# A change to a kernel

A Trainium2 kernel in Tile for eight cores. Each change is traced through the code before it is run; then its result is given, and at the end why.

## The inputs

From the reference program:

~~~python
D_MODEL = 1024
BATCH = 1
SEQ = 256
DEPTH = 2
GRID_W = 64
CTX_LEN = 256
HEAD_DIM = 64
ATTN_WIDTH = D_MODEL // 2
RET_WIDTH = D_MODEL // 4
POOL_WIDTH = D_MODEL // 4
ATTN_Q_HEADS = ATTN_WIDTH // HEAD_DIM
ATTN_KV_HEADS = 2
ATTN_GROUP = ATTN_Q_HEADS // ATTN_KV_HEADS
KV_WIDTH = ATTN_KV_HEADS * HEAD_DIM
RET_HEADS = RET_WIDTH // HEAD_DIM
POOL_WINDOWS = (2, 4, 8, 16)
POOL_GROUP = POOL_WIDTH // len(POOL_WINDOWS)
MIX_WIDTH = ATTN_WIDTH + RET_WIDTH + POOL_WIDTH
IN_WIDTH = ATTN_WIDTH + 2 * KV_WIDTH + 4 * RET_WIDTH + POOL_WIDTH
Q_BLOCK = 128
RET_CHUNK = 128
ROPE_THETA = 10000.0
D_FF = ((8 * D_MODEL // 3 + 127) // 128) * 128
N_EXPERTS = 8
TOP_K = 2
N_DENSE = (DEPTH + 1) // 2
N_MOE = DEPTH // 2
NORM_EPS = 1e-6
kernel_name = 'hybrid_attn_retention_pool_moe_dit'
_drawn_inputs = setup_float32
def setup_float32(seed: int = 0) -> dict:
    key = jax.random.key(0)
    ks = jax.random.split(key, 26)
    nrm = lambda k, shape, s: jax.random.normal(k, shape, jnp.float32) * s
    base_gamma = 1.0 - 2.0 ** (-5.0 - jnp.arange(RET_HEADS, dtype=jnp.float32))
    base_logit = jnp.log(base_gamma) - jnp.log1p(-base_gamma)
    return {
        'x': nrm(ks[0], (BATCH, SEQ, D_MODEL), 1.0),
        'c': nrm(ks[1], (BATCH, D_MODEL), 1.0),
        'ctx': nrm(ks[2], (BATCH, CTX_LEN, D_MODEL), 1.0),
        'c_ctx': nrm(ks[3], (D_MODEL,), 1.0),
        'w_mod': nrm(ks[4], (DEPTH, D_MODEL, 6 * D_MODEL), 0.5 * D_MODEL ** -0.5),
        'b_mod': nrm(ks[5], (DEPTH, 6 * D_MODEL), 0.02),
        'norm_pre_mix': 1.0 + nrm(ks[6], (DEPTH, D_MODEL), 0.05),
        'norm_post_mix': 1.0 + nrm(ks[7], (DEPTH, D_MODEL), 0.05),
        'norm_pre_ffn': 1.0 + nrm(ks[8], (DEPTH, D_MODEL), 0.05),
        'norm_post_ffn': 1.0 + nrm(ks[9], (DEPTH, D_MODEL), 0.05),
        'w_in': nrm(ks[10], (DEPTH, D_MODEL, IN_WIDTH), D_MODEL ** -0.5),
        'w_out': nrm(ks[11], (DEPTH, MIX_WIDTH, D_MODEL), MIX_WIDTH ** -0.5),
        'q_norm': 1.0 + nrm(ks[12], (DEPTH, HEAD_DIM), 0.05),
        'k_norm': 1.0 + nrm(ks[13], (DEPTH, HEAD_DIM), 0.05),
        'ret_decay_logit': jnp.broadcast_to(base_logit, (DEPTH, 2, RET_HEADS)) + nrm(ks[14], (DEPTH, 2, RET_HEADS), 0.1),
        'pool_w': nrm(ks[15], (DEPTH, len(POOL_WINDOWS), POOL_GROUP, POOL_GROUP), POOL_GROUP ** -0.5),
        'pool_scale': 1.0 + nrm(ks[16], (DEPTH, POOL_WIDTH), 0.05),
        'ffn_w1': nrm(ks[17], (N_DENSE, D_MODEL, D_FF), D_MODEL ** -0.5),
        'ffn_w3': nrm(ks[18], (N_DENSE, D_MODEL, D_FF), D_MODEL ** -0.5),
        'ffn_w2': nrm(ks[19], (N_DENSE, D_FF, D_MODEL), D_FF ** -0.5),
        'moe_router': nrm(ks[20], (N_MOE, D_MODEL, N_EXPERTS), D_MODEL ** -0.5),
        'moe_w1': nrm(ks[21], (N_MOE, N_EXPERTS, D_MODEL, D_FF), D_MODEL ** -0.5),
        'moe_w3': nrm(ks[22], (N_MOE, N_EXPERTS, D_MODEL, D_FF), D_MODEL ** -0.5),
        'moe_w2': nrm(ks[23], (N_MOE, N_EXPERTS, D_FF, D_MODEL), D_FF ** -0.5),
    }
def setup_float32(seed=0):
    import zlib
    import numpy as np
    out = dict(_drawn_inputs(seed))
    spreads = {}
    factors = {'q_norm': 7.82, 'k_norm': 8.0}
    for name, (base, spread) in spreads.items():
        noise = np.random.default_rng([zlib.crc32(name.encode()), seed]).standard_normal(out[name].shape)
        drawn = base * np.exp(spread * noise) if base else spread * noise
        out[name] = __import__('jax').numpy.asarray(drawn.astype(out[name].dtype))
    for name, factor in factors.items():
        out[name] = (out[name] * factor).astype(out[name].dtype)
    return out
def setup_inputs():
    return {k: jnp.asarray(v).astype(jnp.bfloat16) for k, v in setup_float32(0).items()}
~~~

## The kernel

This version passes the check below. Parts that the changes do not touch are left out, as marked.

~~~python
import numpy as np
from concourse import bass, mybir
F32 = mybir.dt.float32
F16 = mybir.dt.float16
BF = mybir.dt.bfloat16
ACT = mybir.ActivationFunctionType
ALU = mybir.AluOpType
AX = mybir.AxisListType
EPS = 1e-6
NF = 11
def dbg(nc, name, ap):
    pass
def input_shard_spec():
    c8 = ("core_a", "core_b", "hbm")
    return {
        "ffn_w1": (None, None, c8),
        "ffn_w3": (None, None, c8),
        "ffn_w2": (None, c8, None),
        "moe_w1": (None, ("core_a", "core_b"), None, "hbm"),
        "moe_w3": (None, ("core_a", "core_b"), None, "hbm"),
        "moe_w2": (None, ("core_a", "core_b"), "hbm", None),
    }
def host_tables():
    tok = np.arange(256)
    inv = 10000.0 ** (-np.arange(16, dtype=np.float64) / 16)
    ang = np.stack([(tok // 64)[:, None] * inv, (tok % 64)[:, None] * inv], axis=1)
    cos = np.repeat(np.cos(ang)[:, :, None, :], 2, axis=2)
    sin = np.stack([-np.sin(ang), np.sin(ang)], axis=2)
    cos = cos.reshape(2, 128, 64).transpose(1, 0, 2)
    sin = sin.reshape(2, 128, 64).transpose(1, 0, 2)
    rope = np.stack([cos, sin], axis=1).astype(np.float32).reshape(128, 256)
    amat = np.zeros((4, 256, 256))
    for g, w in enumerate((2, 4, 8, 16)):
        lo = np.clip(tok - w // 2, 0, 256)
        hi = np.clip(tok + w // 2, 0, 256)
        for t in range(256):
            amat[g, lo[t]:hi[t], t] += 1.0 / (hi[t] - lo[t])
            amat[g, t, t] -= 1.0
    amat = amat.reshape(4, 2, 128, 256).transpose(0, 2, 1, 3).reshape(4, 128, 512).astype(np.float16)
    core = np.zeros((8, 32), np.float32)
    for i in range(8):
        core[i, 0] = i % 2
        core[i, 1] = 1 - i % 2
        core[i, 2 + i // 2 * 2] = 1.0
        core[i, 10 + i // 2 * 2 + 1] = 1.0
        core[i, 18:26] = np.arange(8)
    f16 = np.zeros((128, 512), np.float16)
    f16[:, 0:128] = np.eye(128)
    f16[:, 128:256] = np.triu(np.ones((128, 128)), 1)
    f16[:, 256:512] = np.arange(256)[None, :]
    return rope, amat, core, f16
def kernel(tc, ins, outs):
    nc = tc.nc
    out = outs[0]
    rope_h, amat_h, core_h, f16_h = host_tables()
    rope_d = nc.inline_tensor(rope_h, name="rope_tab")
    amat_d = nc.inline_tensor(amat_h, name="pool_tab")
    core_d = nc.inline_tensor(core_h, name="core_tab")
    f16_d = nc.inline_tensor(f16_h, name="f16_tab")
    fin_d = nc.dram_tensor("fin_gather", [256, 1024], BF)
    pid = nc.sync.partition_id()
    r_id = pid // 2
    kv_id = pid // 4
    from contextlib import ExitStack
    with ExitStack() as es:
        main = es.enter_context(tc.sbuf_pool(name="main", bufs=1))
        ps = es.enter_context(tc.psum_pool(name="ps", bufs=1))
        _n = [0]
        def T(pool, shape, dt, name, **kw):
            _n[0] += 1
            return pool.tile(shape, dt, name=f"{name}_{_n[0]}", tag=kw.pop("tag", f"{name}_{_n[0]}"), **kw)
        def PB1(shape, dt=F32):
            _n[0] += 1
            return ps.tile(shape, dt, name=f"pb1_{_n[0]}", tag="b1", bufs=4)
        def PB2(shape, dt=F32):
            _n[0] += 1
            return ps.tile(shape, dt, name=f"pb2_{_n[0]}", tag="b2", bufs=2)
# ... lines 78 to 86 left out
        def W(slot, shape, dt, name):
            _n[0] += 1
            n = int(np.prod(shape[1:]))
            t = main.tile([128, 2816], dt, name=f"{name}_{_n[0]}", tag=f"W{slot}")
            v = t[:, 0:n]
            if len(shape) == 3:
                v = v.rearrange("p (a b) -> p a b", a=shape[1])
            return v
        def mw_load(slot, which, c):
            t = W(slot, [128, 2816], BF, which)
            if which != "moe_w2":
                nc.sync.dma_start(out=t.rearrange("p (e n) -> p e n", e=2),
                                  in_=ins[which][0, :, c * 128:(c + 1) * 128, :].rearrange("e p n -> p e n"))
                return t
            w2 = ins["moe_w2"][0, c // 4, :, :].rearrange("(f p) n -> p f n", p=128)
            c = c % 4
            lo, hi = c * 2816, (c + 1) * 2816
            while lo < hi:
                f, o = divmod(lo, 1024)
                if o == 0 and hi - lo >= 2048:
                    n = (hi - lo) // 1024
                    nc.sync.dma_start(
                        out=t[:, lo - c * 2816:lo - c * 2816 + n * 1024].rearrange("p (f n) -> p f n", n=1024), in_=w2[:, f:f + n, :])
                    lo += n * 1024
                else:
                    n = min(1024 - o, hi - lo)
                    nc.sync.dma_start(out=t[:, lo - c * 2816:lo - c * 2816 + n], in_=w2[:, f, o:o + n])
                    lo += n
            return t
        mw1, mw3, mw2 = {}, {}, {}
        cc = es.enter_context(
            tc.collective(
                replica_groups=[list(range(8))],
                shared_outs=[bufA[:], bufB[:], mixR[0][:], mixR[1][:], modA[:], modB[:], fin_d[:, :]],
                sems=10,
            )
        )
        _s = [0]
        def exchange(dst, src, acq, **kw):
            sem = cc.sems[_s[0]]
            _s[0] += 1
            inc = cc.remote_dma_broadcast_einops(dst, src, remote_sem=sem, **kw)
            cc.wait_inc(sem, inc, acquire=[acq])
        f16t = T(main, [128, 512], F16, "f16t")
        idh = f16t[:, 0:128]
        triu = f16t[:, 128:256]
        iota = f16t[:, 256:512]
# ... lines 134 to 136 left out
        corev = T(main, [128, 32], F32, "corev")
        ropet = T(main, [128, 2, 2, 64], F32, "ropet")
        amat = T(main, [128, 2, 256], F16, "amat")
        early_cm = tc.sbuf_pool(name="early", bufs=1)
        early = early_cm.__enter__()
        crow = T(early, [16, 128], BF, "crow")
        nc.sync.dma_start(out=crow[0:8, :], in_=ins["c_ctx"][:].rearrange("(k p) -> k p", p=128))
        nc.sync.dma_start(out=crow[8:16, :], in_=ins["c"][0, :].rearrange("(k p) -> k p", p=128))
        wmA = W(0, [128, 8, 256], BF, "wmA")
# ... lines 146 to 148 left out
        xt = []
        for t in range(4):
# ... lines 151 to 153 left out
            xt.append(x_)
        nc.gpsimd.dma_start(out=f16t[:], in_=f16_d[:, :])
        brow = T(early, [12, 128], BF, "brow")
        nc.sync.dma_start(out=brow[0:2, :], in_=ins["b_mod"][0, bass.ds(pid * 256, 256)].rearrange("(k p) -> k p", p=128))
        nc.sync.dma_start(
            out=brow[2:6, :], in_=ins["b_mod"][0, bass.ds(pid * 512 + 2048, 512)].rearrange("(k p) -> k p", p=128)
        )
        nc.sync.dma_start(out=brow[6:12, :], in_=ins["b_mod"][1, bass.ds(pid * 768, 768)].rearrange("(k p) -> k p", p=128))
        grow = T(early, [64, 128], BF, "grow")
        for n, key in enumerate(("norm_pre_mix", "norm_post_mix", "norm_pre_ffn", "norm_post_ffn")):
            nc.gpsimd.dma_start(out=grow[16 * n:16 * n + 16, :], in_=ins[key][:, :].rearrange("l (k p) -> (l k) p", p=128))
        nc.sync.dma_start(out=corev[:], in_=core_d[bass.ds(pid, 1), :].to_broadcast([128, 32]))
        COLS = [("q", 0, pid * 64), ("rq", 64, 768 + r_id * 64), ("rg", 128, 1536 + r_id * 64), ("pool", 192, 1792 + r_id * 64),
                ("k", 256, 512 + kv_id * 64), ("v", 320, 640 + kv_id * 64), ("rk", 384, 1024 + r_id * 64), ("rv", 448, 1280 + r_id * 64)]
        def load_win(slot, l):
            ws = [W(slot + h, [128, 4, 512], BF, "win") for h in range(2)]
            for h in range(2):
                for _, o, src in COLS:
                    nc.sync.dma_start(
                        out=ws[h][:, :, o:o + 64],
                        in_=ins["w_in"][l, h * 512:h * 512 + 512, bass.ds(src, 64)].rearrange("(k p) n -> p k n", p=128))
            return [ws[k // 4][:, k % 4, :] for k in range(8)]
        win = [load_win(1, 0), None]
        xo = T(early, [64, 1024], BF, "xo")
        nc.sync.dma_start(out=xo[0:32, :], in_=ins["ctx"][0, bass.ds(pid * 32, 32), :])
        nc.sync.dma_start(out=xo[32:64, :], in_=ins["x"][0, bass.ds(pid * 32, 32), :])
        nc.scalar.dma_start(out=ropet[:], in_=rope_d[:, :])
        nc.sync.dma_start(out=amat[:], in_=amat_d[bass.ds(r_id, 1), :, :].rearrange("g p n -> p (g n)"))
        lgr = T(main, [128, 2, 2], F32, "lgr")
        lgb = T(main, [128, 4], BF, "lgb")
        nc.sync.dma_start(
            out=lgb[:], in_=ins["ret_decay_logit"][:, :, bass.ds(r_id, 1)].rearrange("l d o -> o (l d)").to_broadcast([128, 4])
        )
        gqkb = T(main, [128, 2, 2, 64], BF, "gqkb")
        for l in range(2):
            nc.scalar.dma_start(out=gqkb[:, l, 0, :], in_=ins["q_norm"][l:l + 1, :].to_broadcast([128, 64]))
            nc.scalar.dma_start(out=gqkb[:, l, 1, :], in_=ins["k_norm"][l:l + 1, :].to_broadcast([128, 64]))
        poolw = T(main, [64, 2, 64], BF, "poolw")
        pscale = T(main, [128, 2], BF, "pscale")
# ... lines 193 to 195 left out
        for l in range(2):
            nc.sync.dma_start(out=pscale[64:128, l:l + 1], in_=ins["pool_scale"][l, bass.ds(r_id * 64, 64)].unsqueeze(1))
# ... lines 198 to 206 left out
        def load_wout(slot, l):
            ws = [W(slot, [128, 2, 1024], BF, "wout"), W(slot + 1, [128, 2, 1024], BF, "wout"), W(slot + 2, [128, 2, 1024], BF, "wout"),
                  T(main, [128, 2, 1024], BF, "wout", tag="wout3")[:]]
            for h in range(4):
                nc.scalar.dma_start(out=ws[h][0:64, :, :], in_=ins["w_out"][l, h * 128:h * 128 + 128, :].rearrange("(r p) n -> p r n", p=64))
                for o in range(2):
                    nc.scalar.dma_start(out=ws[h][64:128, o, :], in_=ins["w_out"][l, 512 + o * 256 + h * 64:576 + o * 256 + h * 64, :])
            return [ws[r // 2][:, r % 2, :] for r in range(8)]
        wout = [load_wout(11, 0), None]
        fw1 = W(14, [128, 8, 352], BF, "fw1")
        fw3 = W(15, [128, 8, 352], BF, "fw3")
        fw2a = W(16, [128, 2, 1024], BF, "fw2")
        fw2b = W(17, [128, 1, 1024], BF, "fw2")
        nc.scalar.dma_start(out=fw1, in_=ins["ffn_w1"][0, :, :].rearrange("(k p) n -> p k n", p=128))
        nc.scalar.dma_start(out=fw3, in_=ins["ffn_w3"][0, :, :].rearrange("(k p) n -> p k n", p=128))
        nc.scalar.dma_start(out=fw2a, in_=ins["ffn_w2"][0, 0:256, :].rearrange("(k p) n -> p k n", p=128))
        nc.scalar.dma_start(out=fw2b[0:96, 0, :], in_=ins["ffn_w2"][0, 256:352, :])
        fw2 = [fw2a[:, 0, :], fw2a[:, 1, :], fw2b[:, 0, :]]
        win[1] = load_win(18, 1)
        rout = T(main, [128, 8, 8], BF, "rout")
        nc.scalar.dma_start(out=rout[:], in_=ins["moe_router"][0, :, :].rearrange("(k p) n -> p k n", p=128))
        mw1[0] = mw_load(23, "moe_w1", 0)
# ... lines 229 to 231 left out
        lx = T(main, [128, 4], F32, "lx")
        la = T(main, [128, 4], F32, "la")
        nc.vector.tensor_copy(lx[:], lgb[:])
        nc.vector.tensor_scalar(la[:], lx[:], -1.0, None, ALU.mult)
        nc.vector.tensor_tensor(la[:], la[:], lx[:], ALU.min)
        nc.scalar.activation(la[:], la[:], ACT.Exp)
        nc.scalar.activation(la[:], la[:], ACT.Ln, bias=1.0)
        lgf = lgr[:].rearrange("p a b -> p (a b)")
        nc.vector.tensor_scalar(lx[:], lx[:], 0.0, None, ALU.min)
        nc.vector.tensor_tensor(lgf, lx[:], la[:], ALU.subtract)
        lg256 = T(main, [128, 4], F32, "lg256")
        lgneg = T(main, [128, 4], F32, "lgneg")
        nc.vector.tensor_scalar(lg256[:], lgf, 256.0, None, ALU.mult)
        nc.vector.tensor_scalar(lgneg[:], lgf, -1.0, None, ALU.mult)
        dmat = T(early, [128, 2, 256], F16, "dmat")
        dpos = T(early, [128, 512], F16, "dpos")
        dneg = T(early, [128, 512], F16, "dneg")
        mpos = T(early, [128, 512], F16, "mpos")
        mneg = T(early, [128, 512], F16, "mneg")
        nc.gpsimd.iota(dmat[:], pattern=[[-128, 2], [1, 256]], base=0, channel_multiplier=-1, allow_small_or_imprecise_dtypes=True)
        df = dmat[:].rearrange("p a b -> p (a b)")
        nc.gpsimd.tensor_scalar(dpos[:], df, 0.0, None, ALU.max)
        nc.gpsimd.tensor_scalar(dneg[:], df, -1.0, 0.0, ALU.mult, ALU.max)
        nc.gpsimd.tensor_scalar(mpos[:], df, 0.0, 0.125, ALU.is_ge, ALU.mult)
        nc.gpsimd.tensor_scalar(mneg[:], df, 0.0, 0.125, ALU.is_le, ALU.mult)
        DM, XM = [], []
        for l in range(2):
            dm = T(main, [128, 2, 256], F16, "dm")
            xm = T(main, [128, 2, 256], F16, "xm")
            ta = T(early, [128, 512], F32, "mta", tag="mta")
            tb = T(early, [128, 512], F32, "mtb", tag="mtb")
            f, b = 2 * l, 2 * l + 1
            nc.scalar.activation(ta[:], dpos[:], ACT.Exp, scale=lgf[:, f:f + 1])
            nc.scalar.activation(tb[:], dneg[:], ACT.Exp, scale=lgf[:, b:b + 1])
            nc.gpsimd.tensor_tensor(ta[:], ta[:], mpos[:], ALU.mult)
            nc.gpsimd.tensor_tensor(tb[:], tb[:], mneg[:], ALU.mult)
            nc.gpsimd.tensor_tensor(dm[:].rearrange("p a b -> p (a b)"), ta[:], tb[:], ALU.add)
            tx = T(early, [128, 512], F32, "mtx", tag="mta")
            ty = T(early, [128, 512], F32, "mty", tag="mtb")
            nc.scalar.activation(tx[:], df, ACT.Exp, scale=lgf[:, f:f + 1], bias=lg256[:, f:f + 1])
            nc.scalar.activation(ty[:], df, ACT.Exp, scale=lgneg[:, b:b + 1], bias=lg256[:, b:b + 1])
            nc.gpsimd.tensor_tensor(tx[:], tx[:], ty[:], ALU.add)
            nc.gpsimd.tensor_scalar(xm[:].rearrange("p a b -> p (a b)"), tx[:], 0.125, None, ALU.mult)
            DM.append(dm)
            XM.append(xm)
        CG, SG, GQ = [], [], []
        for l in range(2):
            gq = T(main, [128, 2, 64], F32, "gq")
            gs = T(early, [128, 2, 2, 2, 16], F32, "gs")
            cg = T(main, [128, 2, 2, 64], F32, "cg")
            sg = T(main, [128, 2, 2, 64], F32, "sg")
            nc.gpsimd.tensor_copy(gq[:], gqkb[:, l, :, :])
            gv = gqkb[:, l, :, :].rearrange("p s (b h w) -> p (s b) h w", b=2, h=2)
            gsv = gs[:].rearrange("p s b h w -> p (s b) h w")
            nc.gpsimd.tensor_copy(gsv[:, :, 0, :], gv[:, :, 1, :])
            nc.gpsimd.tensor_copy(gsv[:, :, 1, :], gv[:, :, 0, :])
            for t in range(2):
                nc.gpsimd.tensor_tensor(cg[:, t, :, :], gq[:], ropet[:, 0, t, :].unsqueeze(1).to_broadcast([128, 2, 64]), ALU.mult)
                nc.gpsimd.tensor_tensor(
                    sg[:, t, :, :], gs[:].rearrange("p s b h w -> p s (b h w)"),
                    ropet[:, 1, t, :].unsqueeze(1).to_broadcast([128, 2, 64]), ALU.mult)
            CG.append(cg)
            SG.append(sg)
            GQ.append(gq)
        psc = T(main, [128, 2], F32, "psc")
        nc.vector.tensor_scalar(psc[64:128, :], pscale[64:128, :], corev[64:128, 0:1], None, ALU.mult)
        crf = T(early, [16, 128], F32, "crf")
        cre = T(early, [16, 128], F32, "cre")
        crh = T(early, [16, 128], F16, "crh")
        nc.vector.tensor_copy(crf[:], crow[:])
        nc.scalar.activation(cre[:], crf[:], ACT.Exp, scale=-1.0)
        nc.vector.tensor_scalar(cre[:], cre[:], 1.0, None, ALU.add)
        nc.vector.reciprocal(cre[:], cre[:])
        nc.vector.tensor_tensor(crh[:], crf[:], cre[:], ALU.mult)
        pt = PB1([128, 16], F16)
        nc.tensor.transpose(pt[:], crh[:], idh[0:16, 0:16])
# ... lines 308 to 314 left out
        def mod_blocks(w, dst, nb, b0):
            pm = PB1([128, nb, 2])
            for j in range(nb):
                for k in range(8):
                    nc.tensor.matmul(pm[:, j, :], w[k][:, j * 128:(j + 1) * 128], cTv[:, k, :], start=(k == 0), stop=(k == 7))
            nc.vector.tensor_tensor(dst, pm[:], bT[:, b0:b0 + nb].unsqueeze(2).to_broadcast([128, nb, 2]), ALU.add)
# ... lines 321 to 328 left out
        def gain(n, l):
            return gT[:, n, l, :].unsqueeze(2).to_broadcast([128, 8, 2])
        mAv = modA[:].rearrange("p r (j v) -> p (r j) v", v=2)
        def scale_of(sc, n, l):
            a = T(main, [128, 8, 2], F32, "scale")
            nc.vector.scalar_tensor_tensor(a[:], sc, 1.0, gain(n, l), ALU.add, ALU.mult)
            return a[:]
        preA = {0: scale_of(mAv[:, 8:16, :], 0, 0)}
        preB = {0: mAv[:, 0:8, :]}
        ss = T(early, [128, 4], F32, "ss")
        rs = T(early, [128, 4], F32, "rs")
        xT = [W(3, [128, 8, 256], F16, "xT"), W(4, [128, 8, 256], F16, "xT")]
# ... lines 341 to 358 left out
        hT = [W(5, [128, 8, 256], F16, "hT"), W(6, [128, 8, 256], F16, "hT")]
        for v in range(2):
            for k in range(8):
                nc.vector.tensor_scalar(hT[v][:, k, :], xT[v][:, k, :], preA[0][:, k, v:v + 1], preB[0][:, k, v:v + 1], ALU.mult, ALU.add)
        mw1[2] = mw_load(3, "moe_w1", 2)
        mw1[3] = mw_load(4, "moe_w1", 3)
        pt = PB1([128, 8, 64], BF)
# ... lines 366 to 379 left out
        def gate_of(g, n, l):
            a = T(main, [128, 8, 2], F32, "gate")
            nc.vector.tensor_tensor(a[:], g, gain(n, l), ALU.mult)
            return a[:]
# ... lines 384 to 387 left out
        preA[1] = scale_of(mod1[:, 1, :, :], 0, 1)
        preB[1] = mod1[:, 0, :, :]
        def mixers(l, lhs, pool):
# ... lines 391 to 394 left out
            for pair in (0, 1):
# ... lines 396 to 403 left out
                qv = pj[:].rearrange("p t (s c) -> p t s c", s=2)[:, :, s0:2, 0:64]
# ... lines 405 to 407 left out
                else:
                    nc.scalar.activation(pr_[:, :, 256:448], pj[:, :, 320:512], ACT.Copy)
# ... lines 410 to 432 left out
                for t in range(2):
                    sl = slice(t * 128, t * 128 + 128)
                    if full:
                        nc.tensor.transpose(pq[:, 0, sl], q_[:, t, 0, :], idh)
                        nc.tensor.transpose(pq[:, 2, sl], pr_[:, t, 0:64], idh)
                    nc.tensor.transpose(pq[:, 1, sl], q_[:, t, 1, :], idh)
                    nc.tensor.transpose(pq[:, 3, sl], pr_[:, t, 320:384], idh)
# ... lines 440 to 458 left out
            for pair in ((0, 1) if both else (1,)):
# ... lines 460 to 462 left out
                for i in range(2):
# ... lines 464 to 469 left out
                    P_ = T(pool, [128, nk * 128], F16, "P", tag=f"P{pair}", bufs=2)
                    nc.scalar.activation(P_[:], psc_[:], ACT.Exp, scale=0.125, bias=nb[:, c:c + 1], accum_out=zz[:, c:c + 1])
                    nc.vector.reciprocal(rz[:, c:c + 1], zz[:, c:c + 1])
                    D_ = T(pool, [128, 128], F16, "D", tag="D", bufs=2)
# ... lines 474 to 485 left out
                for kb in range(nk):
                    nc.tensor.matmul(pvo[:, pair, :], pr[kb // 2][:, kb % 2, 256:320], PTs[:, kb, :], start=(kb == 0), stop=(kb == nk - 1))
# ... lines 488 to 490 left out
            for pair in range(v0, 2):
                for kb in range(2):
                    nc.tensor.matmul(pm[:, pair, :], pr[pair][:, kb, 128:192], amat[:, kb, :], start=(kb == 0), stop=(kb == 1))
# ... lines 494 to 499 left out
            SM = {}
            for (kp, qp) in ((0, 0), (0, 1), (1, 1)) if both else ((0, 1), (1, 1)):
# ... lines 502 to 505 left out
                nc.vector.tensor_tensor(sm[:], pS[:], (DM if kp == qp else XM)[l][:], ALU.mult)
                SM[kp, qp] = sm
            po = PB1([128, 4, 64])
            for qp in range(v0, 2):
                for i in range(2):
                    blocks = [(kp, kb) for kp in range(qp + 1) for kb in range(2)]
                    for n, (kp, kb) in enumerate(blocks):
                        nc.tensor.matmul(po[:, qp * 2 + i, :], SM[kp, qp][:, kb, i * 128:i * 128 + 128], pr[kp][:, kb, 384:448],
# ... lines 514 to 529 left out
            for pair in range(v0, 2):
                gsl = sgt[:, 2 * pair:2 * pair + 2, :]
                gin = pr[pair][:, :, 64:128]
                nc.scalar.activation(gsl, gin, ACT.Exp, scale=-1.0)
                nc.gpsimd.tensor_scalar(gsl, gsl, 1.0, None, ALU.add)
                nc.vector.reciprocal(gsl, gsl)
# ... lines 536 to 546 left out
            return pay[:].rearrange("p s v t -> p s (v t)")
        def rstd_fm(src, nt, pool):
            sq = T(pool, [128, 8, nt], BF, "fsq", tag="fsq")
            nc.scalar.activation(sq[:], src, ACT.Square)
            pss = PB1([128, nt])
            for m in range(8):
                nc.tensor.matmul(pss[:], onesb[:], sq[:, m, :], start=(m == 0), stop=(m == 7))
            r = T(pool, [128, nt], F32, "frs", tag="frs", bufs=2)
            nc.scalar.activation(r[:], pss[:], ACT.Ln, scale=1.0 / 1024, bias=EPS)
            nc.scalar.activation(r[:], r[:], ACT.Exp, scale=-0.5)
            return r[:].unsqueeze(1).to_broadcast([128, 8, nt])
        def residual(res, y, G, nt, pool):
            nv = nt // 32
            r = rstd_fm(y, nt, pool)
            t = T(pool, [128, 8, nt], F32, "rt", tag="rt")
            nc.vector.tensor_tensor(t[:], y, r, ALU.mult)
            for v in range(nv):
                tv = t[:, :, v * 32:v * 32 + 32]
                nc.vector.tensor_tensor(tv, tv, G[:, :, v + 2 - nv:v + 3 - nv].to_broadcast([128, 8, 32]), ALU.mult)
            nc.vector.tensor_tensor(res, res, t[:], ALU.add)
        def prenorm(res, A, B, nt, pool):
            nv = nt // 32
            r = rstd_fm(res, nt, pool)
            t = T(pool, [128, 8, nt], F32, "rt", tag="rt")
            h = T(pool, [128, 8, nt], F16, "hp", tag="hp")
            nc.vector.tensor_tensor(t[:], res, r, ALU.mult)
            for v in range(nv):
                tv = t[:, :, v * 32:v * 32 + 32]
                nc.vector.tensor_tensor(tv, tv, A[:, :, v + 2 - nv:v + 3 - nv].to_broadcast([128, 8, 32]), ALU.mult)
                nc.vector.tensor_tensor(h[:, :, v * 32:v * 32 + 32], tv, B[:, :, v + 2 - nv:v + 3 - nv].to_broadcast([128, 8, 32]), ALU.add)
            return h
        def outproj(l, nt):
            pmx = PB1([128, 8, nt])
            for m in range(8):
                for r in range(8):
                    nc.tensor.matmul(pmx[:, m, :], wout[l][r][:, m * 128:(m + 1) * 128], mixR[l][:, r, :], start=(r == 0), stop=(r == 7))
            return pmx
        phase = tc.sbuf_pool(name="ph1", bufs=1, reuse_waits="tile")
        early = phase.__enter__()
# ... lines 586 to 590 left out
        early = phase.__enter__()
# ... lines 592 to 599 left out
        g = T(early, [128, 3, 512], BF, "g")
        FT = [(0, 128), (128, 128), (256, 96)]
# ... lines 602 to 612 left out
        part = T(early, [128, 8, 8, 64], BF, "part")
# ... lines 614 to 622 left out
        py = PB1([128, 8, 64])
# ... lines 624 to 706 left out
        sl_ = main.tile([128, 2, 1024], F16, name="sel", tag="wout3")
# ... lines 708 to 716 left out
        for e in range(2):
# ... lines 718 to 736 left out
        psT = PB1([128, 2, 2, 256], F16)
# ... lines 738 to 783 left out
        py = PB1([128, 8, 32])
# ... lines 785 to 798 left out
~~~

## The check

Each version is built for the chip and then run in the instruction-level simulator with its race detector on. The run must end, and the outputs must be finite and agree with the reference within bounds. A version can fail by a data race, a semaphore race, a deadlock, NaN or inf, wrong values, a read of memory that it has not written, or a refusal by the build. The simulator fills memory that was never written with NaN and refuses most reads of bytes that still belong to an earlier tile. Tile gives a tile its slot at its first write; tiles of one tag take their slots in the order in which the code first writes them, while other ready work may be reordered; a deadlock over slots is found when the kernel is built. The race detector takes semaphore waits and drains, with what follows from them, as order. Queue order serves between TensorE's matmuls and transposes, except in the row-tile case below; on another engine it does not order a compute instruction's write after an earlier compute instruction's read, whatever the distance. It also counts as data races, when nothing orders them, two engines on one PSUM bank and 32-partition quadrant, reads included; two matmuls from different row tiles of one tiling mode into one bank and quadrant; and two Pool instructions in which different Q7 cores both read or both write the same 16 partitions, the cores being counted from each operand's start partition. A wait on an engine's compute instruction covers its earlier compute instructions. Most reads of SBUF or PSUM bytes last written under another tensor's name are refused, padding included.

## Change 1, to the kernel above

~~~diff
--- before.py
+++ after.py
@@ -48,15 +48,19 @@
     f16[:, 0:128] = np.eye(128)
     f16[:, 128:256] = np.triu(np.ones((128, 128)), 1)
     f16[:, 256:512] = np.arange(256)[None, :]
-    return rope, amat, core, f16
+    d = tok[None, :] - tok[:, None]
+    rt = np.stack([np.maximum(d, 0), np.maximum(-d, 0), 0.125 * (d >= 0), 0.125 * (d <= 0), d])
+    rt = rt.reshape(5, 2, 128, 256).transpose(2, 0, 1, 3).reshape(128, 2560).astype(np.float16)
+    return rope, amat, core, f16, rt
 def kernel(tc, ins, outs):
     nc = tc.nc
     out = outs[0]
-    rope_h, amat_h, core_h, f16_h = host_tables()
+    rope_h, amat_h, core_h, f16_h, ret_h = host_tables()
     rope_d = nc.inline_tensor(rope_h, name="rope_tab")
     amat_d = nc.inline_tensor(amat_h, name="pool_tab")
     core_d = nc.inline_tensor(core_h, name="core_tab")
     f16_d = nc.inline_tensor(f16_h, name="f16_tab")
+    ret_d = nc.inline_tensor(ret_h, name="ret_tab")
     fin_d = nc.dram_tensor("fin_gather", [256, 1024], BF)
     pid = nc.sync.partition_id()
     r_id = pid // 2
@@ -139,6 +143,7 @@
         amat = T(main, [128, 2, 256], F16, "amat")
         early_cm = tc.sbuf_pool(name="early", bufs=1)
         early = early_cm.__enter__()
+        nc.scalar.preload_act_table_set("natural_log_exp_and_others")
         crow = T(early, [16, 128], BF, "crow")
         nc.sync.dma_start(out=crow[0:8, :], in_=ins["c_ctx"][:].rearrange("(k p) -> k p", p=128))
         nc.sync.dma_start(out=crow[8:16, :], in_=ins["c"][0, :].rearrange("(k p) -> k p", p=128))
@@ -146,6 +151,8 @@
         nc.sync.dma_start(
             out=wmA, in_=ins["w_mod"][0, :, bass.ds(pid * 256, 256)].rearrange("(k p) n -> p k n", p=128)
         )
+        brow = T(early, [12, 128], BF, "brow")
+        nc.sync.dma_start(out=brow[0:2, :], in_=ins["b_mod"][0, bass.ds(pid * 256, 256)].rearrange("(k p) -> k p", p=128))
         xt = []
         for t in range(4):
             x_ = T(early, [128, 1024], BF, "xt")
@@ -153,48 +160,45 @@
             nc.scalar.dma_start(out=x_[:], in_=src[0, (t % 2) * 128:(t % 2) * 128 + 128, :])
             xt.append(x_)
         nc.gpsimd.dma_start(out=f16t[:], in_=f16_d[:, :])
-        brow = T(early, [12, 128], BF, "brow")
-        nc.sync.dma_start(out=brow[0:2, :], in_=ins["b_mod"][0, bass.ds(pid * 256, 256)].rearrange("(k p) -> k p", p=128))
-        nc.sync.dma_start(
-            out=brow[2:6, :], in_=ins["b_mod"][0, bass.ds(pid * 512 + 2048, 512)].rearrange("(k p) -> k p", p=128)
-        )
-        nc.sync.dma_start(out=brow[6:12, :], in_=ins["b_mod"][1, bass.ds(pid * 768, 768)].rearrange("(k p) -> k p", p=128))
         grow = T(early, [64, 128], BF, "grow")
         for n, key in enumerate(("norm_pre_mix", "norm_post_mix", "norm_pre_ffn", "norm_post_ffn")):
             nc.gpsimd.dma_start(out=grow[16 * n:16 * n + 16, :], in_=ins[key][:, :].rearrange("l (k p) -> (l k) p", p=128))
-        nc.sync.dma_start(out=corev[:], in_=core_d[bass.ds(pid, 1), :].to_broadcast([128, 32]))
-        COLS = [("q", 0, pid * 64), ("rq", 64, 768 + r_id * 64), ("rg", 128, 1536 + r_id * 64), ("pool", 192, 1792 + r_id * 64),
-                ("k", 256, 512 + kv_id * 64), ("v", 320, 640 + kv_id * 64), ("rk", 384, 1024 + r_id * 64), ("rv", 448, 1280 + r_id * 64)]
+        gqkb = T(main, [128, 2, 2, 64], BF, "gqkb")
+        nc.gpsimd.dma_start(out=gqkb[:, :, 0, :], in_=ins["q_norm"][:, :].unsqueeze(0).to_broadcast([128, 2, 64]))
+        nc.gpsimd.dma_start(out=gqkb[:, :, 1, :], in_=ins["k_norm"][:, :].unsqueeze(0).to_broadcast([128, 2, 64]))
+        nc.gpsimd.dma_start(out=ropet[:], in_=rope_d[:, :])
+        rtab = T(early, [128, 5, 512], F16, "rtab")
+        nc.gpsimd.dma_start(out=rtab[:], in_=ret_d[:, :])
         def load_win(slot, l):
             ws = [W(slot + h, [128, 4, 512], BF, "win") for h in range(2)]
             for h in range(2):
-                for _, o, src in COLS:
-                    nc.sync.dma_start(
-                        out=ws[h][:, :, o:o + 64],
-                        in_=ins["w_in"][l, h * 512:h * 512 + 512, bass.ds(src, 64)].rearrange("(k p) n -> p k n", p=128))
+                rows = ins["w_in"][l, h * 512:h * 512 + 512, :].rearrange("(k p) n -> p k n", p=128)
+                nc.sync.dma_start(out=ws[h][:, :, 0:64], in_=rows[:, :, bass.ds(pid * 64, 64)])
+                for o, src, n, st in ((64, 1536 + r_id * 64, 2, 256), (192, 768 + r_id * 64, 3, 256), (384, 512 + kv_id * 64, 2, 128)):
+                    for i in range(n):
+                        nc.sync.dma_start(out=ws[h][:, :, o + i * 64:o + i * 64 + 64], in_=rows[:, :, bass.ds(src + i * st, 64)])
             return [ws[k // 4][:, k % 4, :] for k in range(8)]
         win = [load_win(1, 0), None]
-        xo = T(early, [64, 1024], BF, "xo")
-        nc.sync.dma_start(out=xo[0:32, :], in_=ins["ctx"][0, bass.ds(pid * 32, 32), :])
-        nc.sync.dma_start(out=xo[32:64, :], in_=ins["x"][0, bass.ds(pid * 32, 32), :])
-        nc.scalar.dma_start(out=ropet[:], in_=rope_d[:, :])
-        nc.sync.dma_start(out=amat[:], in_=amat_d[bass.ds(r_id, 1), :, :].rearrange("g p n -> p (g n)"))
+        nc.sync.dma_start(out=corev[:], in_=core_d[bass.ds(pid, 1), :].to_broadcast([128, 32]))
         lgr = T(main, [128, 2, 2], F32, "lgr")
         lgb = T(main, [128, 4], BF, "lgb")
         nc.sync.dma_start(
             out=lgb[:], in_=ins["ret_decay_logit"][:, :, bass.ds(r_id, 1)].rearrange("l d o -> o (l d)").to_broadcast([128, 4])
         )
-        gqkb = T(main, [128, 2, 2, 64], BF, "gqkb")
-        for l in range(2):
-            nc.scalar.dma_start(out=gqkb[:, l, 0, :], in_=ins["q_norm"][l:l + 1, :].to_broadcast([128, 64]))
-            nc.scalar.dma_start(out=gqkb[:, l, 1, :], in_=ins["k_norm"][l:l + 1, :].to_broadcast([128, 64]))
+        nc.sync.dma_start(out=amat[:], in_=amat_d[bass.ds(r_id, 1), :, :].rearrange("g p n -> p (g n)"))
+        nc.sync.dma_start(
+            out=brow[2:6, :], in_=ins["b_mod"][0, bass.ds(pid * 512 + 2048, 512)].rearrange("(k p) -> k p", p=128)
+        )
+        nc.sync.dma_start(out=brow[6:12, :], in_=ins["b_mod"][1, bass.ds(pid * 768, 768)].rearrange("(k p) -> k p", p=128))
         poolw = T(main, [64, 2, 64], BF, "poolw")
         pscale = T(main, [128, 2], BF, "pscale")
         nc.sync.dma_start(
             out=poolw[:], in_=ins["pool_w"][:, bass.ds(r_id, 1), :, :].rearrange("l o c d -> c (l o) d")
         )
-        for l in range(2):
-            nc.sync.dma_start(out=pscale[64:128, l:l + 1], in_=ins["pool_scale"][l, bass.ds(r_id * 64, 64)].unsqueeze(1))
+        nc.sync.dma_start(out=pscale[64:128, :], in_=ins["pool_scale"][:, bass.ds(r_id * 64, 64)].rearrange("l p -> p l"))
+        xo = T(early, [64, 1024], BF, "xo")
+        nc.sync.dma_start(out=xo[0:32, :], in_=ins["ctx"][0, bass.ds(pid * 32, 32), :])
+        nc.sync.dma_start(out=xo[32:64, :], in_=ins["x"][0, bass.ds(pid * 32, 32), :])
         wmB = []
         for h in range(4):
             t = W(7 + h, [128, 2, 1280], BF, "wmB")
@@ -208,100 +212,33 @@
             ws = [W(slot, [128, 2, 1024], BF, "wout"), W(slot + 1, [128, 2, 1024], BF, "wout"), W(slot + 2, [128, 2, 1024], BF, "wout"),
                   T(main, [128, 2, 1024], BF, "wout", tag="wout3")[:]]
             for h in range(4):
-                nc.scalar.dma_start(out=ws[h][0:64, :, :], in_=ins["w_out"][l, h * 128:h * 128 + 128, :].rearrange("(r p) n -> p r n", p=64))
-                for o in range(2):
-                    nc.scalar.dma_start(out=ws[h][64:128, o, :], in_=ins["w_out"][l, 512 + o * 256 + h * 64:576 + o * 256 + h * 64, :])
+                nc.sync.dma_start(out=ws[h][0:64, :, :], in_=ins["w_out"][l, h * 128:h * 128 + 128, :].rearrange("(r p) n -> p r n", p=64))
+                nc.sync.dma_start(out=ws[h][64:128, :, :],
+                                  in_=ins["w_out"][l, 512:1024, :].rearrange("(o q p) n -> q p o n", o=2, q=4)[h])
             return [ws[r // 2][:, r % 2, :] for r in range(8)]
         wout = [load_wout(11, 0), None]
         fw1 = W(14, [128, 8, 352], BF, "fw1")
         fw3 = W(15, [128, 8, 352], BF, "fw3")
         fw2a = W(16, [128, 2, 1024], BF, "fw2")
         fw2b = W(17, [128, 1, 1024], BF, "fw2")
-        nc.scalar.dma_start(out=fw1, in_=ins["ffn_w1"][0, :, :].rearrange("(k p) n -> p k n", p=128))
-        nc.scalar.dma_start(out=fw3, in_=ins["ffn_w3"][0, :, :].rearrange("(k p) n -> p k n", p=128))
-        nc.scalar.dma_start(out=fw2a, in_=ins["ffn_w2"][0, 0:256, :].rearrange("(k p) n -> p k n", p=128))
-        nc.scalar.dma_start(out=fw2b[0:96, 0, :], in_=ins["ffn_w2"][0, 256:352, :])
+        nc.sync.dma_start(out=fw1, in_=ins["ffn_w1"][0, :, :].rearrange("(k p) n -> p k n", p=128))
+        nc.sync.dma_start(out=fw3, in_=ins["ffn_w3"][0, :, :].rearrange("(k p) n -> p k n", p=128))
+        nc.sync.dma_start(out=fw2a, in_=ins["ffn_w2"][0, 0:256, :].rearrange("(k p) n -> p k n", p=128))
+        nc.sync.dma_start(out=fw2b[0:96, 0, :], in_=ins["ffn_w2"][0, 256:352, :])
         fw2 = [fw2a[:, 0, :], fw2a[:, 1, :], fw2b[:, 0, :]]
         win[1] = load_win(18, 1)
         rout = T(main, [128, 8, 8], BF, "rout")
-        nc.scalar.dma_start(out=rout[:], in_=ins["moe_router"][0, :, :].rearrange("(k p) n -> p k n", p=128))
+        nc.sync.dma_start(out=rout[:], in_=ins["moe_router"][0, :, :].rearrange("(k p) n -> p k n", p=128))
         mw1[0] = mw_load(23, "moe_w1", 0)
         nc.vector.tensor_copy(idb[:], idh)
         nc.vector.memset(onesb[:], 1.0)
         nc.vector.memset(onesh[:], 1.0)
-        lx = T(main, [128, 4], F32, "lx")
-        la = T(main, [128, 4], F32, "la")
-        nc.vector.tensor_copy(lx[:], lgb[:])
-        nc.vector.tensor_scalar(la[:], lx[:], -1.0, None, ALU.mult)
-        nc.vector.tensor_tensor(la[:], la[:], lx[:], ALU.min)
-        nc.scalar.activation(la[:], la[:], ACT.Exp)
-        nc.scalar.activation(la[:], la[:], ACT.Ln, bias=1.0)
-        lgf = lgr[:].rearrange("p a b -> p (a b)")
-        nc.vector.tensor_scalar(lx[:], lx[:], 0.0, None, ALU.min)
-        nc.vector.tensor_tensor(lgf, lx[:], la[:], ALU.subtract)
-        lg256 = T(main, [128, 4], F32, "lg256")
-        lgneg = T(main, [128, 4], F32, "lgneg")
-        nc.vector.tensor_scalar(lg256[:], lgf, 256.0, None, ALU.mult)
-        nc.vector.tensor_scalar(lgneg[:], lgf, -1.0, None, ALU.mult)
-        dmat = T(early, [128, 2, 256], F16, "dmat")
-        dpos = T(early, [128, 512], F16, "dpos")
-        dneg = T(early, [128, 512], F16, "dneg")
-        mpos = T(early, [128, 512], F16, "mpos")
-        mneg = T(early, [128, 512], F16, "mneg")
-        nc.gpsimd.iota(dmat[:], pattern=[[-128, 2], [1, 256]], base=0, channel_multiplier=-1, allow_small_or_imprecise_dtypes=True)
-        df = dmat[:].rearrange("p a b -> p (a b)")
-        nc.gpsimd.tensor_scalar(dpos[:], df, 0.0, None, ALU.max)
-        nc.gpsimd.tensor_scalar(dneg[:], df, -1.0, 0.0, ALU.mult, ALU.max)
-        nc.gpsimd.tensor_scalar(mpos[:], df, 0.0, 0.125, ALU.is_ge, ALU.mult)
-        nc.gpsimd.tensor_scalar(mneg[:], df, 0.0, 0.125, ALU.is_le, ALU.mult)
-        DM, XM = [], []
-        for l in range(2):
-            dm = T(main, [128, 2, 256], F16, "dm")
-            xm = T(main, [128, 2, 256], F16, "xm")
-            ta = T(early, [128, 512], F32, "mta", tag="mta")
-            tb = T(early, [128, 512], F32, "mtb", tag="mtb")
-            f, b = 2 * l, 2 * l + 1
-            nc.scalar.activation(ta[:], dpos[:], ACT.Exp, scale=lgf[:, f:f + 1])
-            nc.scalar.activation(tb[:], dneg[:], ACT.Exp, scale=lgf[:, b:b + 1])
-            nc.gpsimd.tensor_tensor(ta[:], ta[:], mpos[:], ALU.mult)
-            nc.gpsimd.tensor_tensor(tb[:], tb[:], mneg[:], ALU.mult)
-            nc.gpsimd.tensor_tensor(dm[:].rearrange("p a b -> p (a b)"), ta[:], tb[:], ALU.add)
-            tx = T(early, [128, 512], F32, "mtx", tag="mta")
-            ty = T(early, [128, 512], F32, "mty", tag="mtb")
-            nc.scalar.activation(tx[:], df, ACT.Exp, scale=lgf[:, f:f + 1], bias=lg256[:, f:f + 1])
-            nc.scalar.activation(ty[:], df, ACT.Exp, scale=lgneg[:, b:b + 1], bias=lg256[:, b:b + 1])
-            nc.gpsimd.tensor_tensor(tx[:], tx[:], ty[:], ALU.add)
-            nc.gpsimd.tensor_scalar(xm[:].rearrange("p a b -> p (a b)"), tx[:], 0.125, None, ALU.mult)
-            DM.append(dm)
-            XM.append(xm)
-        CG, SG, GQ = [], [], []
-        for l in range(2):
-            gq = T(main, [128, 2, 64], F32, "gq")
-            gs = T(early, [128, 2, 2, 2, 16], F32, "gs")
-            cg = T(main, [128, 2, 2, 64], F32, "cg")
-            sg = T(main, [128, 2, 2, 64], F32, "sg")
-            nc.gpsimd.tensor_copy(gq[:], gqkb[:, l, :, :])
-            gv = gqkb[:, l, :, :].rearrange("p s (b h w) -> p (s b) h w", b=2, h=2)
-            gsv = gs[:].rearrange("p s b h w -> p (s b) h w")
-            nc.gpsimd.tensor_copy(gsv[:, :, 0, :], gv[:, :, 1, :])
-            nc.gpsimd.tensor_copy(gsv[:, :, 1, :], gv[:, :, 0, :])
-            for t in range(2):
-                nc.gpsimd.tensor_tensor(cg[:, t, :, :], gq[:], ropet[:, 0, t, :].unsqueeze(1).to_broadcast([128, 2, 64]), ALU.mult)
-                nc.gpsimd.tensor_tensor(
-                    sg[:, t, :, :], gs[:].rearrange("p s b h w -> p s (b h w)"),
-                    ropet[:, 1, t, :].unsqueeze(1).to_broadcast([128, 2, 64]), ALU.mult)
-            CG.append(cg)
-            SG.append(sg)
-            GQ.append(gq)
-        psc = T(main, [128, 2], F32, "psc")
-        nc.vector.tensor_scalar(psc[64:128, :], pscale[64:128, :], corev[64:128, 0:1], None, ALU.mult)
         crf = T(early, [16, 128], F32, "crf")
         cre = T(early, [16, 128], F32, "cre")
         crh = T(early, [16, 128], F16, "crh")
         nc.vector.tensor_copy(crf[:], crow[:])
         nc.scalar.activation(cre[:], crf[:], ACT.Exp, scale=-1.0)
-        nc.vector.tensor_scalar(cre[:], cre[:], 1.0, None, ALU.add)
-        nc.vector.reciprocal(cre[:], cre[:])
+        nc.gpsimd.tensor_scalar(cre[:], cre[:], 1.0, -1.0, ALU.add, ALU.pow)
         nc.vector.tensor_tensor(crh[:], crf[:], cre[:], ALU.mult)
         pt = PB1([128, 16], F16)
         nc.tensor.transpose(pt[:], crh[:], idh[0:16, 0:16])
@@ -359,9 +296,63 @@
         hT = [W(5, [128, 8, 256], F16, "hT"), W(6, [128, 8, 256], F16, "hT")]
         for v in range(2):
             for k in range(8):
-                nc.vector.tensor_scalar(hT[v][:, k, :], xT[v][:, k, :], preA[0][:, k, v:v + 1], preB[0][:, k, v:v + 1], ALU.mult, ALU.add)
+                if k % 2:
+                    nc.scalar.activation(hT[v][:, k, :], xT[v][:, k, :], ACT.Identity, scale=preA[0][:, k, v:v + 1], bias=preB[0][:, k, v:v + 1])
+                else:
+                    nc.vector.tensor_scalar(hT[v][:, k, :], xT[v][:, k, :], preA[0][:, k, v:v + 1], preB[0][:, k, v:v + 1], ALU.mult, ALU.add)
         mw1[2] = mw_load(3, "moe_w1", 2)
         mw1[3] = mw_load(4, "moe_w1", 3)
+        lx = T(main, [128, 4], F32, "lx")
+        la = T(main, [128, 4], F32, "la")
+        nc.vector.tensor_copy(lx[:], lgb[:])
+        nc.vector.tensor_scalar(la[:], lx[:], -1.0, None, ALU.mult)
+        nc.vector.tensor_tensor(la[:], la[:], lx[:], ALU.min)
+        nc.scalar.activation(la[:], la[:], ACT.Exp)
+        nc.scalar.activation(la[:], la[:], ACT.Ln, bias=1.0)
+        lgf = lgr[:].rearrange("p a b -> p (a b)")
+        nc.vector.tensor_scalar(lx[:], lx[:], 0.0, None, ALU.min)
+        nc.vector.tensor_tensor(lgf, lx[:], la[:], ALU.subtract)
+        lg256 = T(main, [128, 4], F32, "lg256")
+        lgneg = T(main, [128, 4], F32, "lgneg")
+        nc.vector.tensor_scalar(lg256[:], lgf, 256.0, float(np.log(0.125)), ALU.mult, ALU.add)
+        nc.vector.tensor_scalar(lgneg[:], lgf, -1.0, None, ALU.mult)
+        DM, XM = [], []
+        for l in range(2):
+            dm = T(main, [128, 512], F16, "dm")
+            xm = T(main, [128, 512], F16, "xm")
+            f, b = 2 * l, 2 * l + 1
+            tm = [T(early, [128, 512], F16, "mt", tag=f"mt{i}") for i in range(4)]
+            nc.scalar.activation(tm[0][:], rtab[:, 0, :], ACT.Exp, scale=lgf[:, f:f + 1])
+            nc.scalar.activation(tm[1][:], rtab[:, 1, :], ACT.Exp, scale=lgf[:, b:b + 1])
+            nc.vector.tensor_tensor(tm[0][:], tm[0][:], rtab[:, 2, :], ALU.mult)
+            nc.vector.tensor_tensor(tm[1][:], tm[1][:], rtab[:, 3, :], ALU.mult)
+            nc.vector.tensor_tensor(dm[:], tm[0][:], tm[1][:], ALU.add)
+            nc.scalar.activation(tm[2][:], rtab[:, 4, :], ACT.Exp, scale=lgf[:, f:f + 1], bias=lg256[:, f:f + 1])
+            nc.scalar.activation(tm[3][:], rtab[:, 4, :], ACT.Exp, scale=lgneg[:, b:b + 1], bias=lg256[:, b:b + 1])
+            nc.vector.tensor_tensor(xm[:], tm[2][:], tm[3][:], ALU.add)
+            DM.append(dm)
+            XM.append(xm)
+        CG, SG, GQ = [], [], []
+        for l in range(2):
+            gq = T(main, [128, 2, 64], F32, "gq")
+            gs = T(early, [128, 2, 2, 2, 16], F32, "gs")
+            cg = T(main, [128, 2, 2, 64], F32, "cg")
+            sg = T(main, [128, 2, 2, 64], F32, "sg")
+            nc.gpsimd.tensor_copy(gq[:], gqkb[:, l, :, :])
+            gv = gqkb[:, l, :, :].rearrange("p s (b h w) -> p (s b) h w", b=2, h=2)
+            gsv = gs[:].rearrange("p s b h w -> p (s b) h w")
+            nc.gpsimd.tensor_copy(gsv[:, :, 0, :], gv[:, :, 1, :])
+            nc.gpsimd.tensor_copy(gsv[:, :, 1, :], gv[:, :, 0, :])
+            for t in range(2):
+                nc.gpsimd.tensor_tensor(cg[:, t, :, :], gq[:], ropet[:, 0, t, :].unsqueeze(1).to_broadcast([128, 2, 64]), ALU.mult)
+                nc.gpsimd.tensor_tensor(
+                    sg[:, t, :, :], gs[:].rearrange("p s b h w -> p s (b h w)"),
+                    ropet[:, 1, t, :].unsqueeze(1).to_broadcast([128, 2, 64]), ALU.mult)
+            CG.append(cg)
+            SG.append(sg)
+            GQ.append(gq)
+        psc = T(main, [128, 2], F32, "psc")
+        nc.vector.tensor_scalar(psc[64:128, :], pscale[64:128, :], corev[64:128, 0:1], None, ALU.mult)
         pt = PB1([128, 8, 64], BF)
         for k in range(8):
             nc.tensor.transpose(pt[:, k, :], xo[:, k * 128:(k + 1) * 128], idb[0:64, 0:64])
@@ -401,12 +392,12 @@
                         nc.tensor.matmul(pj[:, t, c0:512], lhs(pair, t, k), w[k][:, c0:512], start=(k == 0), stop=(k == 7))
                 s0 = 0 if full else 1
                 ns = 2 - s0
-                qv = pj[:].rearrange("p t (s c) -> p t s c", s=2)[:, :, s0:2, 0:64]
+                qv = pj[:].rearrange("p t (s c) -> p t s c", s=4)[:, :, 3 * s0:4:3, 0:64]
                 pr_ = T(pool, [128, 2, 448], F16, "pr", tag=f"pr{pair}")
                 if full:
                     nc.scalar.activation(pr_[:], pj[:, :, 64:512], ACT.Copy)
                 else:
-                    nc.scalar.activation(pr_[:, :, 256:448], pj[:, :, 320:512], ACT.Copy)
+                    nc.scalar.activation(pr_[:, :, 192:448], pj[:, :, 256:512], ACT.Copy)
                 pr[pair] = pr_
                 sq = T(pool, [128, 2, 2, 64], F32, "sq", tag="qsq", bufs=2)
                 nc.scalar.activation(sq[:, :, s0:2, :], qv, ACT.Square)
@@ -434,9 +425,9 @@
                     sl = slice(t * 128, t * 128 + 128)
                     if full:
                         nc.tensor.transpose(pq[:, 0, sl], q_[:, t, 0, :], idh)
-                        nc.tensor.transpose(pq[:, 2, sl], pr_[:, t, 0:64], idh)
+                        nc.tensor.transpose(pq[:, 2, sl], pr_[:, t, 128:192], idh)
                     nc.tensor.transpose(pq[:, 1, sl], q_[:, t, 1, :], idh)
-                    nc.tensor.transpose(pq[:, 3, sl], pr_[:, t, 320:384], idh)
+                    nc.tensor.transpose(pq[:, 3, sl], pr_[:, t, 192:256], idh)
                 qk = T(pool, [64, 4, 256], F16, "qkT", tag=f"qkT{pair}")
                 if full:
                     nc.vector.tensor_copy(qk[:], pq[:])
@@ -484,13 +475,13 @@
                     else:
                         nc.vector.tensor_copy(PTs[:, 2 * kp:2 * kp + 2, :], pp[:])
                 for kb in range(nk):
-                    nc.tensor.matmul(pvo[:, pair, :], pr[kb // 2][:, kb % 2, 256:320], PTs[:, kb, :], start=(kb == 0), stop=(kb == nk - 1))
+                    nc.tensor.matmul(pvo[:, pair, :], pr[kb // 2][:, kb % 2, 384:448], PTs[:, kb, :], start=(kb == 0), stop=(kb == nk - 1))
             v0 = 0 if both else 1
             nc.scalar.activation(pay_v[0:64], pvo[:, v0:2, :].rearrange("p v (s t) -> p v s t", s=8), ACT.Copy)
             pm = PB1([64, 2, 256])
             for pair in range(v0, 2):
                 for kb in range(2):
-                    nc.tensor.matmul(pm[:, pair, :], pr[pair][:, kb, 128:192], amat[:, kb, :], start=(kb == 0), stop=(kb == 1))
+                    nc.tensor.matmul(pm[:, pair, :], pr[pair][:, kb, 64:128], amat[:, kb, :], start=(kb == 0), stop=(kb == 1))
             mixd = T(pool, [64, 2, 256], F16, "mixd", tag="mixd")
             nc.scalar.activation(mixd[:, v0:2, :], pm[:, v0:2, :], ACT.Copy)
             py = PB1([128, 2, 256])
@@ -503,14 +494,14 @@
                 for kb in range(2):
                     nc.tensor.matmul(pS[:, kb, :], qkT[kp][:, 3, kb * 128:kb * 128 + 128], qkT[qp][:, 2, :], start=True, stop=True)
                 sm = T(pool, [128, 2, 256], BF, "sm", tag=f"sm{kp}{qp}")
-                nc.vector.tensor_tensor(sm[:], pS[:], (DM if kp == qp else XM)[l][:], ALU.mult)
+                nc.vector.tensor_tensor(sm[:], pS[:], (DM if kp == qp else XM)[l][:].rearrange("p (a b) -> p a b", a=2), ALU.mult)
                 SM[kp, qp] = sm
             po = PB1([128, 4, 64])
             for qp in range(v0, 2):
                 for i in range(2):
                     blocks = [(kp, kb) for kp in range(qp + 1) for kb in range(2)]
                     for n, (kp, kb) in enumerate(blocks):
-                        nc.tensor.matmul(po[:, qp * 2 + i, :], SM[kp, qp][:, kb, i * 128:i * 128 + 128], pr[kp][:, kb, 384:448],
+                        nc.tensor.matmul(po[:, qp * 2 + i, :], SM[kp, qp][:, kb, i * 128:i * 128 + 128], pr[kp][:, kb, 256:320],
                                          start=(n == 0), stop=(n == len(blocks) - 1))
             t0 = v0 * 2
             nt4 = 4 - t0
@@ -529,10 +520,9 @@
             sgt = T(pool, [128, 4, 64], F32, "sgt", tag="sgt")
             for pair in range(v0, 2):
                 gsl = sgt[:, 2 * pair:2 * pair + 2, :]
-                gin = pr[pair][:, :, 64:128]
+                gin = pr[pair][:, :, 0:64]
                 nc.scalar.activation(gsl, gin, ACT.Exp, scale=-1.0)
-                nc.gpsimd.tensor_scalar(gsl, gsl, 1.0, None, ALU.add)
-                nc.vector.reciprocal(gsl, gsl)
+                nc.gpsimd.tensor_scalar(gsl, gsl, 1.0, -1.0, ALU.add, ALU.pow)
                 nc.gpsimd.tensor_tensor(gsl, gsl, gin, ALU.mult)
             nc.vector.tensor_tensor(xc[:, t0:4, :], xc[:, t0:4, :], bc(vr[:, t0:4]), ALU.mult)
             yt = T(pool, [128, 4, 64], F16, "yt", tag="yt")
@@ -597,6 +587,7 @@
         dbg(nc, "xres0", xres[:])
         h = prenorm(xres[:], ffnA[0], ffnB[0], 64, early)
         exchange(hR.rearrange("p r m t -> p r (m t)"), h[:].rearrange("p m t -> p (m t)"), hR, repeat="R p f -> S p R f")
+        nc.scalar.preload_act_table_set("silu_and_others")
         g = T(early, [128, 3, 512], BF, "g")
         FT = [(0, 128), (128, 128), (256, 96)]
         for f, (o, n) in enumerate(FT):
@@ -610,6 +601,7 @@
             nc.vector.tensor_tensor(g[0:n, f, :], s[0:n, :], p3[0:n, :], ALU.mult)
         mw3[7] = mw_load(14, "moe_w3", 7)
         mw2[0] = mw_load(15, "moe_w2", 0)
+        nc.scalar.preload_act_table_set("natural_log_exp_and_others")
         part = T(early, [128, 8, 8, 64], BF, "part")
         for m in range(8):
             pp = PB1([128, 8, 64])
@@ -714,6 +706,7 @@
             for t in range(2):
                 nc.vector.tensor_scalar(selg[:, e, t, :], iota, pos[:, t, e:e + 1], gt[:, t, e:e + 1], ALU.is_equal, ALU.mult)
         ge = T(late, [128, NF, 2, 256], BF, "ge")
+        nc.scalar.preload_act_table_set("silu_and_others")
         for e in range(2):
             hg = T(late, [128, 8, 256], BF, "hg", tag=f"hg{e}")
             for m in range(0, 8, 2):
@@ -734,6 +727,7 @@
                 s = T(late, [128, 256], F32, "es", tag="es", bufs=2)
                 nc.scalar.activation(s[:], p[:, 0, :], ACT.Silu)
                 nc.vector.tensor_tensor(ge[:, f, e, :], s[:], p[:, 1, :], ALU.mult)
+        nc.scalar.preload_act_table_set("natural_log_exp_and_others")
         psT = PB1([128, 2, 2, 256], F16)
         for e in range(2):
             for b in range(2):
~~~

### Trace

1. The hunks, in order.
 - `host_tables` returns a fifth table `rt`, inlined as `ret_d`.
 - `preload_act_table_set` is added five times on ScalarE.
 - `brow[0:2]` is loaded earlier, and `brow[2:6]` and `brow[6:12]` later.
 - `gqkb` and `ropet` move to the GpSimd queue, and `rtab` (early pool) is loaded there.
 - `load_win` permutes the 64-wide column blocks.
 - `corev`, `amat`, `xo` are reordered, and the `pscale` load becomes one DMA.
 - `load_wout`, `fw1`, `fw3`, `fw2a`, `fw2b`, `rout` go from the ScalarE to the SP queue.
 - `cre` and `sgt` reciprocals become a GpSimd add followed by `ALU.pow`.
 - Odd `k` of `hT` goes to ScalarE.
 - The decay, mask, rope-gain and `psc` block moves below `hT`, using `rtab` and tags `mt0`..`mt3`.
 - In `mixers`, the slices of `pj` and `pr` follow the new column order, and `DM`/`XM` are viewed as `[128,2,256]`.

2. The table. `d = tok[None, :] - tok[:, None]` gives d[s,t] = t - s. `reshape(5, 2, 128, 256).transpose(2, 0, 1, 3)` puts s = 128a + p at partition p, column a*256 + t. The removed iota with `[[-128, 2], [1, 256]]` and `channel_multiplier=-1` gave t - 128a - p, the same number. At p=0, a=1, t=255 both give 127. Planes 0..4 are max(d,0), max(-d,0), the two 0.125 masks and d. Integers up to 255 are exact in fp16. `rtab` is [128,5,512], 2560 elements per partition, and `ret_d` is [128,2560], so the counts agree.

3. The masks. `dm` is exp(dpos·lg_f)·mask + exp(dneg·lg_b)·mask, as before, with fp16 intermediates of at most 1. For `xm` the old final multiply by 0.125 becomes a bias: `lg256` is 256·lg + ln 0.125, used in both exponentials, so each carries the factor once. Is `lg256` read anywhere expecting the old value? The printed readers are the `tm[2]` and `tm[3]` lines only. At d=0 with lg near -0.032, each term is about 0.125·e^-8.1 ≈ 4e-5. That is subnormal in fp16 with spacing 6e-8, a relative error near 1e-3 on a small weight, and the old `xm` was rounded to fp16 as well. No wrong value arises here.

4. Tags `mt0`..`mt3`, bufs=1. Trip l=0 first writes mt0, mt1, mt2, mt3 in that order. For l=1, mt0 waits for the `dm` add of l=0, which needs only mt0 and mt1 of l=0. mt2 waits for the `xm` add of l=0. No wait points forward, so no slot cycle. Space: the five old fp16 tiles were 5·1024 = 5120 B and `rtab` is 5120 B; `mta`+`mtb` were 4096 B and four `mt` tiles are 4096 B. The total is unchanged.

5. Column order. `load_win` now writes q 0; then 64: 1536 (rg), 128: 1792 (pool); then 192: 768 (rq), 256: 1024 (rk), 320: 1280 (rv); then 384: 512 (k), 448: 640 (v), each plus its head offset. All eight old sources appear once, and 64+2·64 = 192, 192+3·64 = 384, 384+2·64 = 512 cover the tile. `pr_` is shifted by 64: rg 0, pool 64, rq 128, rk 192, rv 256, k 320, v 384.
 The readers: `128:192` into slot 2 is rq, `192:256` into slot 3 is rk, `384:448` in `pvo` is v, `64:128` with `amat` is pool, `256:320` in `po` is rv, `0:64` in `gin` is rg. All match.

6. The `qv` view. `s=4` gives blocks of 128; `3 * s0:4:3` is 0:4:3, blocks 0 and 3, when full, so columns 0 and 384, q and k. With s0=1 it is 3:4:3, only k. Shapes are [128,2,2,64] and [128,2,1,64], as before. The stride between q and k goes from 256 to 384 while t steps 512. Could a hidden regrouping of `(t s)` no longer be one step? Lines 410 to 432 are left out; the printed use, `sq[:, :, s0:2, :]` from `qv`, keeps the dimensions apart. The verdict cannot rest on the unseen lines.

7. The not-full branch. The copy is `pr_[:, :, 192:448]` from `pj[:, :, 256:512]`. The old code read columns 256 (k) and 320:512 in this branch, so `c0`, set in a left-out line, must be at most 256 there. The new reads are rk 256, rv 320, k 384, v 448, all at or above 256. The reads `pr[0]` rk, rv and v lie in 192:448, written. No NaN is read.

8. `hT` on ScalarE. `activation(..., ACT.Identity, scale=preA..., bias=preB...)` computes scale·x + bias, the same as mult, add. Is `preB` of a legal dtype for a bias? `preA` is F32, and the Trainium skill's page on VectorE requires two [P,1] scalars of one instruction to share a dtype; the even-`k` instruction pairs them, so `preB` is F32 too. Both writers touch disjoint `k` slices and each feeds TensorE through Tile's semaphores.

9. The `pow` operands. `cre` and `gsl` are F32 in SBUF, so GpSimd touches no PSUM. Base 1+exp(-x) is above 1, and power -1 gives the reciprocal; no zero base, no NaN. All operands start at partition 0, so each core stays on its own 16 partitions. The in-place update and the following multiply are ordered by Tile. Whether GpSimd accepts `pow` the Trainium skill does not say.

10. DMAs. `q_norm` [2,64] becomes [1,2,64], broadcast to [128,2,64] into `gqkb[:, :, 0, :]`: equal shapes, and no cast. `pscale[64:128, :]` is [64,2] and `"l p -> p l"` gives [64,2]; its last dimension is strided, which costs one descriptor per element, 128 in all, far under 65,535. For w_out, `(o q p)` with `[h]` selects row 512 + o·256 + h·64 + p, exactly the old start `512 + o * 256 + h * 64`. Partitions 64 to 127 are filled for both `o`. `brow` has all 12 rows written: 0:2, 2:6, 6:12.

11. Moved readers. `corev` is written before `psc`, `ropet` and `gqkb` before `cg`/`sg`, `lgb` before `lx`. `DM`, `XM`, `CG` and `psc` are bound before `mixers` is defined. Could lines 308 to 358 need one earlier? They are left out; the printed lines between, `mod_blocks`, `scale_of`, `preA`, use none. The SP queue now carries loads of initially free slots 11 to 17; these come before `mw_load(3, ...)`, so none waits behind a later release.

12. The table preloads. `silu_and_others` stands ahead of the Silu block and the exp/ln set returns before the next Ln and Exp. If scheduling moves one, the back end places a load before every activation that needs one, by the ScalarE page of the Trainium skill, so the cost is time. `natural_log_exp_and_others` is a known name; the other is not listed there.

13. Weighing. No printed access is unwritten, unordered or misindexed. The riskiest new access is the `pr` slice set under the permuted columns, closed by `rows[:, :, bass.ds(src + i * st, 64)]`, whose offsets agree with all six readers. The remaining doubt is a build refusal, over the `qv` stride in unseen lines or `pow` on GpSimd. The forecast is a pass.

Verdict before the run: it passes the check (chance of passing: 77 in 100).

### Result

The version was refused by the build.

~~~text
AssertionError: tensor_scalar on nc.gpsimd: op0=add and op1=pow must each be one of bypass, add, subtract, mult, max, min, is_equal, is_gt, is_ge, is_le, is_lt, the Pool engine's TENSOR_SCALAR op set (neuron-cc: NCC_IXCG966 "Instruction engine check failed (Pool)"; a bit-vector op pair is a Vector-engine-only form there, NCC_IBIR766). not_equal and the bit-vector ops run on nc.vector.tensor_scalar; divide, pow, mod and abs_max on neither engine's tensor_scalar
~~~

## Why change 1 failed

Another version passed the same check. Against the failing version:

~~~diff
--- before.py
+++ after.py
@@ -238,7 +238,8 @@
         crh = T(early, [16, 128], F16, "crh")
         nc.vector.tensor_copy(crf[:], crow[:])
         nc.scalar.activation(cre[:], crf[:], ACT.Exp, scale=-1.0)
-        nc.gpsimd.tensor_scalar(cre[:], cre[:], 1.0, -1.0, ALU.add, ALU.pow)
+        nc.vector.tensor_scalar(cre[:], cre[:], 1.0, None, ALU.add)
+        nc.vector.reciprocal(cre[:], cre[:])
         nc.vector.tensor_tensor(crh[:], crf[:], cre[:], ALU.mult)
         pt = PB1([128, 16], F16)
         nc.tensor.transpose(pt[:], crh[:], idh[0:16, 0:16])
@@ -522,7 +523,8 @@
                 gsl = sgt[:, 2 * pair:2 * pair + 2, :]
                 gin = pr[pair][:, :, 0:64]
                 nc.scalar.activation(gsl, gin, ACT.Exp, scale=-1.0)
-                nc.gpsimd.tensor_scalar(gsl, gsl, 1.0, -1.0, ALU.add, ALU.pow)
+                nc.gpsimd.tensor_scalar(gsl, gsl, 1.0, None, ALU.add)
+                nc.vector.reciprocal(gsl, gsl)
                 nc.gpsimd.tensor_tensor(gsl, gsl, gin, ALU.mult)
             nc.vector.tensor_tensor(xc[:, t0:4, :], xc[:, t0:4, :], bc(vr[:, t0:4]), ALU.mult)
             yt = T(pool, [128, 4, 64], F16, "yt", tag="yt")
~~~

The build stops at a `tensor_scalar` on GpSimd whose second op is `pow`. The message gives the rule: on `nc.gpsimd`, both `op0` and `op1` must come from bypass, add, subtract, mult, max, min and the listed comparisons. `pow` is not among them, and the message adds that divide, pow, mod and abs_max run on neither engine's `tensor_scalar`.

Change 1 wrote the pair twice. One is `nc.gpsimd.tensor_scalar(cre[:], cre[:], 1.0, -1.0, ALU.add, ALU.pow)`; the other is the same pair on `gsl` in `mixers`. The message names no operand. The `cre` line is likely the one that raised it, since it is traced first; the `gsl` line would be refused by the same assertion.

The passing version removes both. For `cre` it uses `nc.vector.tensor_scalar(cre[:], cre[:], 1.0, None, ALU.add)` followed by `nc.vector.reciprocal(cre[:], cre[:])`. For `gsl` it keeps the add on GpSimd and takes the reciprocal on VectorE. This is a cure: the same value 1/(1+exp(-x)) is computed with allowed instructions. These are also the forms that the kernel before change 1 used, and that kernel passed the build. Moving the fused pair to `nc.vector` unchanged would not have helped, by the message.

On a chip. The build refuses this version, so no program exists and nothing reaches a chip.

The trace in hindsight. Step 9 reached the deciding lines and let them through. It checked memory, dtype, the base of the power and the core ranges, then wrote "Whether GpSimd accepts `pow` the Trainium skill does not say", and step 13 still forecast a pass with `pow` as a leftover doubt. Legality of the op on that engine was the open question, and it was left open.

The printed code gave a hint. Before the change, GpSimd's `tensor_scalar` calls used only `max`, `mult`, `is_ge`, `is_le` and `add`, and the reciprocal was handed to `nc.vector.reciprocal` even between two GpSimd operations on `gsl`. The change put a new op into both places, and no printed line of the kernel before the change showed `pow` on any engine. That pointed to a risk without proving it; the exact op set is in the message.

Step 1 says "added five times"; the diff adds the preload in five places, so its count holds. Step 8's ScalarE `Identity` form raised no objection in the passing version.

To carry over. When a change fuses an operation into a GpSimd `tensor_scalar`, check both ops against the Pool engine's `TENSOR_SCALAR` set; `pow` is outside it and, by the message, runs on VectorE's `tensor_scalar` no better, so 1/(1+x) cannot be fused this way; an add and a separate `nc.vector.reciprocal`, as in the passing version, is one form that works.
